# A change to a kernel

A Trainium2 kernel in raw Bass. Each change is traced through the code before it is run; then its result is given, and at the end why.

## The inputs

From the reference program:

~~~python
D_MODEL = 1024
BATCH = 1
SEQ = 256
DEPTH = 2
GRID_W = 64
CTX_LEN = 256
ROPE_BASE = 10000.0
LN_EPS = 1e-5
DEEPNORM_ALPHA = (2 * DEPTH) ** 0.25
DEEPNORM_BETA = (8 * DEPTH) ** -0.25
N_EVEN = (DEPTH + 1) // 2
N_ODD = DEPTH // 2
H_A = 4
DK_A = D_MODEL // 8
DV_A = D_MODEL // 8
CHUNK_A = 128
RET_EXP_FWD = 5.0
RET_EXP_BWD = 5.5
H_B = 4
DK_B = D_MODEL // 16
DV_B = D_MODEL // 8
GLA_RANK = 16
GLA_TAU = 16.0
CHUNK_B = 64
AB_SPLITS = (H_A * DK_A, H_A * DK_A, H_A * DV_A, H_A * DV_A,
             H_B * DK_B, H_B * DK_B, H_B * DV_B, H_B * DV_B, GLA_RANK, GLA_RANK)
AB_IN = sum(AB_SPLITS)
AB_OUT = H_A * DV_A + H_B * DV_B
H_C = 8
DH_C = D_MODEL // 16
DV_C = 2 * DH_C
Q_BLOCK = 128
C_SPLITS = (H_C * 2 * DH_C, H_C * 2 * DH_C, H_C * DV_C)
C_IN = sum(C_SPLITS)
C_OUT = H_C * DV_C
LAMBDA_STD = 0.1
N_GROUPS = 4
EXPERTS_PER_GROUP = 8
N_EXPERTS = N_GROUPS * EXPERTS_PER_GROUP
TOP_K_EXPERT = 2
D_EXPERT = D_MODEL // 2
MOE_BLOCK = 128
N_ODD_2 = DEPTH // 2
def setup_inputs(seed=0):
    out = dict(first_inputs(seed))
    for name, value in second_inputs(seed + 1).items():
        if name != "x":
            out[name + "_2"] = value
    return out
def setup_inputs(seed=0):
    import zlib
    import numpy as np
    out = dict(_drawn_inputs(seed))
    spreads = {}
    factors = {'ada_b': 7.418,
     'ln1_b': 3.44,
     'ln2_b': 3.356,
     'ab_w_lr_f': 7.678,
     'ab_b_lr_f': 24.279,
     'ab_w_lr_b': 6.684,
     'ab_b_lr_b': 8.0,
     'ab_gn_a': 8.0,
     'ab_gn_b': 8.0,
     'c_lq1': 7.359,
     'c_lk1': 6.981,
     'c_lq2': 8.0,
     'c_lk2': 6.637,
     'c_subln_g': 8.0,
     'moe_b_grp': 8.0,
     'moe_b_rexp': 8.0,
     'ctx_2': 4.907,
     'a_q_ln_g_2': 8.0,
     'a_kv_ln_g_2': 8.0,
     'a_w_uq_2': 2.962,
     'a_w_uk_2': 3.304,
     'a_q_norm_g_2': 8.0,
     'a_k_norm_g_2': 8.0,
     'b_conf_dw_b_2': 8.0,
     'b_conf_ln_g_2': 42.873,
     'b_conf_ln_b_2': 119.047,
     'norm2_g_2': 5.653}
    for name, (base, spread) in spreads.items():
        noise = np.random.default_rng([zlib.crc32(name.encode()), seed]).standard_normal(out[name].shape)
        drawn = base * np.exp(spread * noise) if base else spread * noise
        out[name] = jnp.asarray(drawn.astype(out[name].dtype))
    for name, factor in factors.items():
        out[name] = (out[name] * factor).astype(out[name].dtype)
    return out
~~~

## The kernel

This version passes the check below. Parts that the changes do not touch are left out, as marked.

~~~python
from contextlib import ExitStack
import math
import numpy as np
import concourse.bass as bass
from concourse import mybir
from concourse.alu_op_type import AluOpType as ALU
F32 = mybir.dt.float32
BF16 = mybir.dt.bfloat16
I32 = mybir.dt.int32
U32 = mybir.dt.uint32
ACT = mybir.ActivationFunctionType
AX_X = mybir.AxisListType.X
P = 128
D = 1024
# ... lines 15 to 21 left out
R = 6
SLOT = 2048
# ... lines 24 to 31 left out
S = 64
ZP = 4096
MOE_BUFFERS = (10240, 15104, 12288, 12544, 13568, 14080, 14592, 15240)
# ... lines 35 to 42 left out
def rope_tables(head, quarter):
    tok = np.arange(SEQ)
    inv = 10000.0 ** (-np.arange(quarter, dtype=np.float64) / quarter)
    row, col = (tok // 64)[:, None] * inv, (tok % 64)[:, None] * inv
    ang = np.concatenate([row, row, col, col], 1)
# ... lines 48 to 71 left out
def fourier_tables():
    n = np.arange(SEQ)
    a = 2 * np.pi * np.outer(n, n) / SEQ
    tokens = np.concatenate([np.cos(a), np.sin(a)], 1)
# ... lines 76 to 78 left out
    return (tokens.astype(np.float32).reshape(2, P, T).transpose(1, 0, 2).reshape(P, -1).copy(),
# ... lines 80 to 97 left out
def dims(ap, *free):
    return bass.AP(tensor=ap.tensor, offset=ap.offset, ap=[list(ap.ap[0])] + [list(f) for f in free])
def rows_to_all(ap_row, n):
    return bass.AP(tensor=ap_row.tensor, offset=ap_row.offset, ap=[[0, P], [1, n]])
# ... lines 102 to 105 left out
class Program:
    def __init__(self, nc, ctx, I, out):
        self.nc, self.I, self.out = nc, I, out
# ... lines 109 to 116 left out
        self.ring = sb("ring", R * SLOT)
# ... lines 118 to 123 left out
        self.stat = sb("stat", 512)
        self.pw = sb("pw", 64)
        self.arena = sb("arena", ARENA)
        self.ident = self.misc[:, 0:P]
        self.before = self.misc[:, P:2 * P]
# ... lines 129 to 141 left out
        self.sem = {n: count(n) for n in (
            "silu_done", "h_ready",
            "turned", "exp_done", "max_done",
            "proj_done", "x_taken", "stat_ready", "z_ready", "z_turned", "zT_ready", "first_part", "rest_ready",
            "second_part", "logits_done", "m_ready", "counted", "sums_in", "lam_exp", "exp_in", "exp_out", "x_normed", "x_unmixed", "row_scaled", "taps_turned", "taps_in", "gated", "conv_done", "vec_in", "bias_in", "x_in", "mods_in", "ada_bias", "ada_done", "ada_added", "ada_stored",
            "score_done", "gateup_done", "down_done", "mix_done", "aT_ready", "o_out", "o_done", "stored")}
        self.hands = [count(f"hand{i}") for i in range(34)]
        self.W = []
        self.sent = 0
        self.used = 0
        self.place = []
        self.slot_loads = [0] * R
        self.released = [(s, None, 0) for s in range(R)]
        self.mods = nc.dram_tensor("mods_scratch", (4 * 2 * 6 * D,), F32).ap()
        self.made = nc.dram_tensor("made_scratch", (MADE, D), F32).ap()
        self.ex = [{n: ctx.enter_context(nc.semaphore(f"ex{l}_{n}")) for n in (
            "picked", "gathered", "tokens", "used", "silu", "hidden", "turned", "hT", "made", "stored", "shifted", "tables")} for l in range(2)]
        self.spare_in = [[ctx.enter_context(nc.semaphore(f"spare{l}_in{m}")) for m in range(R)] for l in range(2)]
        self.over_in = [[ctx.enter_context(nc.semaphore(f"over{l}_in{m}")) for m in range(R)] for l in range(2)]
        self.rows_in = [ctx.enter_context(nc.semaphore(f"rows_in{t}")) for t in range(4)]
        self.cleared = ctx.enter_context(nc.semaphore("cleared"))
    def signals(self, *names):
        assert len(names) <= len(self.hands)
        S_ = dict(zip(names, self.hands))
        return S_, (lambda n, k: (S_[n].sem, S_[n].at(k))), (lambda n: (S_[n].up(), 1))
    def stage(self):
        for c in self.counts:
            c.base = c.total
# ... lines 170 to 189 left out
    def slot(self, i):
        self.assign(i + 1)
        _, k, n = self.W[i]
        s = self.place[i][0]
        return self.ring[:, s * SLOT:s * SLOT + k * n].rearrange("p (k n) -> p k n", k=k)
    def feed(self, sp):
        self.assign(len(self.W))
        while self.sent < len(self.place):
# ... lines 198 to 201 left out
            sp.dma_start(self.slot(i), self.W[i][0]).then_inc(self.loaded[s], 16)
# ... lines 203 to 212 left out
    def A(self, off, n):
        assert off + n <= ARENA, (off, n)
        return self.arena[:, off:off + n]
    def st_linear(self, lhsT, chunks, dest):
# ... lines 217 to 224 left out
        with self.stage() as block:
            @block.tensor
            def _(pe):
                g0 = 0
                for ci, (ns, tiles, ncols) in enumerate(chunks):
                    kts = sum(self.W[self.used + j][1] for j in range(ns))
                    kt = 0
                    for j in range(ns):
                        self.arrived(pe, self.used)
                        sl, kk = self.slot(self.used), self.W[self.used][1]
# ... lines 235 to 256 left out
            def _(act):
                for g, (ci, m, bank, on_act) in enumerate(groups):
                    if on_act:
                        act.wait_ge(self.pe_done.sem, self.pe_done.at(g + 1))
                        nc.scalar.activation(dest(ci, m), self.bank[bank][:, 0:chunks[ci][2]],
                                             ACT.Copy).then_inc(self.act_done.up(), 1)
# ... lines 263 to 283 left out
    def st_linear_hosting(self, lhsT, chunks, dest, rounds, unmix=None, tables=None, beside=None):
# ... lines 285 to 288 left out
        after, at = [], 0
# ... lines 290 to 297 left out
        with self.stage() as block:
            @block.tensor
            def _(pe):
                def ada(n, l, r, k):
# ... lines 302 to 304 left out
                    sl = self.slot(self.used)
# ... lines 306 to 314 left out
                for tiles in chunks:
# ... lines 316 to 318 left out
                    halves = [self.slot(a), self.slot(a + 1)]
# ... lines 320 to 340 left out
            def _(pool):
# ... lines 342 to 348 left out
                if tables is not None:
                    tables(pool)
                for n, (l, r) in enumerate(rounds):
# ... lines 352 to 354 left out
                    for j in range(4):
                        pool.dma_start(kept[32 * j:32 * j + 32, :], bass.AP(tensor=b.tensor, offset=b.offset + 2048 * r + 512 * j,
                                                                          ap=[[0, 32], [1, 512]])).then_inc(ada_bias.up(16), 16)
                    pool.wait_ge(ada_added.sem, ada_added.at(n + 1))
                    for v in range(2):
                        pool.dma_start(bass.AP(tensor=self.mods.tensor, offset=self.mods.offset + (2 * l + v) * 6 * D + 2048 * r,
# ... lines 361 to 363 left out
            def _(act):
                for g in range(0, len(groups), 2):
                    act.wait_ge(self.pe_done.sem, self.pe_done.at(g + 1))
                    nc.scalar.activation(dest(*groups[g]), self.bank[g % 6][:, :], ACT.Copy).then_inc(self.act_done.up(), 1)
# ... lines 368 to 392 left out
    def load_mod(self, sp, l, lo, hi, vecs):
        p = P // len(vecs)
        for half, v in enumerate(vecs):
            sp.dma_start(self.mod[p * half:p * half + p, lo * D:hi * D],
                         bass.AP(tensor=self.mods.tensor, offset=self.mods.offset + (2 * l + v) * 6 * D + lo * D,
# ... lines 398 to 401 left out
    def st_transpose(self, src, nt, put, prep=None, nb=KT, bw=P, scale=1.0):
# ... lines 403 to 406 left out
        with self.stage() as block:
# ... lines 408 to 422 left out
            def _(act):
                for n in range(0, len(groups), 2):
                    dst, bank = taken(act, n)
                    nc.scalar.activation(dst, bank, ACT.Copy, scale=scale)
# ... lines 427 to 477 left out
        V_, stat = self.nc.vector, self.stat
# ... lines 479 to 490 left out
    def st_start(self):
        nc, I = self.nc, self.I
# ... lines 493 to 495 left out
        with self.stage() as block:
            @block.tensor
            def _(pe):
# ... lines 499 to 501 left out
                for k in range(KT):
                    self.arrived(pe, self.used)
                    sl = self.slot(self.used)
# ... lines 505 to 518 left out
            def _(act):
                for v, src in enumerate(vecs):
                    act.dma_start(self.arena[8 * v:8 * v + 8, RAW:RAW + P],
                                  bass.AP(tensor=src.tensor, offset=src.offset, ap=[[P, KT], [1, P]])).then_inc(vec_in.up(16), 16)
# ... lines 523 to 556 left out
    def mixer_ab(self):
        nc, I, A, bank, actT, mod, stat, sm = self.nc, self.I, self.A, self.bank, self.actT, self.mod, self.stat, self.sem
        O, VA, G, LA, VB, LRT, QBT, QAT, TMP, GT = 0, 4096, 6144, 10240, 12288, 14336, 14848, 16896, 20992, 23040
# ... lines 560 to 566 left out
        S_, at, up = self.signals(*names)
# ... lines 568 to 575 left out
        def tables(pool):
# ... lines 577 to 583 left out
        self.st_linear_hosting(lambda m, k: actT[:, k * T + m * P:k * T + m * P + P], AB_CHUNKS, dest, AB_ROUNDS, tables=tables)
# ... lines 585 to 599 left out
        with self.stage() as block:
            @block.tensor
            def _(pe):
# ... lines 603 to 642 left out
                def make_states(p):
# ... lines 644 to 646 left out
                    for d in range(2):
                        for n in range(7):
                            c = order[d][n]
                            t, half = c // 2, c % 2
                            for h in range(2):
                                rows = slice(64 * half, 64 * half + 64)
                                mm = nc.tensor.matmul(
                                    bank[4 + 2 * d + half][64 * h:64 * h + 64, t * P:(t + 1) * P],
                                    self.arena[rows, KTOK[p] + d * T + t * P + 64 * h:KTOK[p] + d * T + t * P + 64 * h + 64],
                                    self.arena[rows, VB + t * 512 + (2 * p + h) * P:VB + t * 512 + (2 * p + h + 1) * P],
                                    start=True, stop=True)
                    mm.then_inc(*up("state_made"))
                def make_att(p):
                    pe.wait_ge(*at("exp_out", 8 * p + 8))
                    for h in range(2):
                        for d in range(2):
                            for t in range(4):
                                rows = slice(64 * h, 64 * h + 64)
                                mm = nc.tensor.matmul(bank[2 * h + d][:, t * P:(t + 1) * P],
                                                      self.arena[rows, KD[p] + d * T + t * P:KD[p] + d * T + (t + 1) * P],
                                                      self.arena[rows, QD[p] + d * T + t * P:QD[p] + d * T + (t + 1) * P], start=True, stop=True)
                            mm.then_inc(*up("att_made"))
                def combine(p, h, t, out):
                    rows = slice(64 * h, 64 * h + 64)
                    nc.tensor.matmul(out, att(p, t, h), A(VB + t * 512 + (2 * p + h) * P, P), start=True, stop=False, skip_group_check=True)
                    rest = [(half, d) for half in range(2) for d in range(2) if 2 * t + half != order[d][0]]
                    for i, (half, d) in enumerate(rest):
                        c = 2 * t + half
                        mm = nc.tensor.matmul(out[64 * half:64 * half + 64, :],
                                              self.arena[rows, QD[p] + d * T + c * 64:QD[p] + d * T + c * 64 + 64],
                                              states(p, d, c)[rows, :], start=False, stop=(i == len(rest) - 1), skip_group_check=True)
# ... lines 678 to 751 left out
            def _(sp):
                self.feed(sp)
                sp.wait_ge(self.pool_done.sem, self.pool_done.at(1))
                sp.dma_start(self.made[NE * S:MADE, :].rearrange("(p r) (h d) -> p (r h) d", p=P, h=2),
# ... lines 756 to 771 left out
            def _(act):
                def take_o(n, t, half):
                    act.wait_ge(*at("o_turned", n + 1))
                    nc.scalar.activation(dims(A(QAT + half * 2048 + t * P, 1), [T, 4], [1, P]), bank[n % 4][:, :], ACT.Copy).then_inc(*up("o_taken"))
# ... lines 776 to 785 left out
                def take_keys(p):
                    act.wait_ge(*at("decayed", 6 * p + 6))
                    for d in range(2):
                        act.wait_ge(*at("k_turned", 2 * p + d + 1))
                        nc.scalar.activation(A(KTOK[p] + d * T, T), bank[turn_bank[p][d]][:, :], ACT.Copy).then_inc(*up("k_taken"))
                def take_mix(h):
                    act.wait_ge(*at("mix_done", h + 1))
                    nc.scalar.activation(dims(A(O + h * P, 1), [D, 4], [1, P]), bank[6 + h % 2][:, :], ACT.Copy).then_inc(*up("mix_out"))
                act.wait_ge(*at("lr_done", 1))
                nc.scalar.activation(self.arena[0:32, LRT:LRT + 512], bank[7][0:32, :], ACT.Copy).then_inc(*up("lr_taken"))
                for t in range(4):
                    act.wait_ge(*at("qb_turned", t + 1))
                    nc.scalar.activation(dims(A(QBT + t * P, 1), [T, 4], [1, P]), bank[3 + t][:, :], ACT.Copy).then_inc(*up("qb_taken"))
# ... lines 799 to 819 left out
                for h in range(2):
                    act.wait_ge(*at("c_made", h + 1))
                    nc.scalar.activation(dims(A(O + 512 + h * P, 1), [D, 4], [1, P]), bank[4 + h][:, :], ACT.Copy).then_inc(*up("c_taken"))
# ... lines 823 to 825 left out
                for n, t in enumerate(last):
                    for g in range(2):
                        act.wait_ge(*at("tile_turned", 2 * n + g + 1))
                        nc.scalar.activation(self.put_for_mixed(t, g), dims(bank[2 * n + g][:, :], [P, 4], [1, P]),
                                             ACT.Copy)
            @block.vector
            def _(dve):
# ... lines 833 to 851 left out
                def take_att(p):
                    for n in range(4):
                        h, d = n // 2, n % 2
                        dve.wait_ge(*at("att_made", 4 * p + n + 1))
                        V_.copy_predicated(dims(actT[:, ATT[p] + h * P:], [256, 4], [1, P]),
                                           dims(A(GT + 640 + 256 * d, 1).bitcast(I32), [0, 4], [1, P]),
# ... lines 858 to 952 left out
    def pair_sources(self, layer, p):
        a, b = [self.pieces_of(lambda w: w[layer].rearrange("(h two) r c -> h two r c", two=2)[bass.ds(p, 1), i, :, :])
                for i in range(2)]
        return [piece for both in zip(b, a) for piece in both]
    def expert_sources(self, layer, e):
        return self.pieces_of(lambda w: w[layer][bass.ds(e, 1), :, :])
# ... lines 959 to 965 left out
    def moe(self, layer, nt):
        nc, I, A = self.nc, self.I, self.A
        Z = 0
        YS, RS, PK, XS, SG, HH, HT, TAB = MOE_BUFFERS
# ... lines 970 to 972 left out
        part = lambda i, t: A(ZP + 2048 * i, nt * 512).bitcast(BF16)[:, t * D:(t + 1) * D].rearrange("p (c k q) -> p c k q", c=2, q=P)
        L, GL, GM, GI, GF, GE, ES, EM, EI, EF = [W0 + 160 * i for i in range(10)]
        TMP, C1, V = W0 + 1600, W0 + 1900, W0 + 1950
        self.OV = W0 + 2000
        G2, B2, PROD = YS, XS, (SG, HH)
        X, bank, sm, stat = AX_X, self.bank, self.sem, self.stat
# ... lines 979 to 983 left out
        with self.stage() as block:
            @block.tensor
            def _(pe):
                first = self.used
                halves = [[self.slot(first + 2 * c + j) for j in range(2)] for c in range(2)]
# ... lines 989 to 1029 left out
            def _(sp):
# ... lines 1031 to 1033 left out
                for n in range(2):
                    src, k, _ = first_pair[R + 2 + n]
                    sp.dma_start(A(OVW + n * SLOT, SLOT).rearrange("p (k n) -> p k n", k=k), src).then_inc(self.spare_in[layer][2 + n], 16)
# ... lines 1037 to 1049 left out
            def _(act):
                def take_turned(t):
                    for g in range(2):
                        act.wait_ge(z_turned.sem, z_turned.at(2 * t + g + 1))
                        ins = nc.scalar.activation(dims(self.actT[:, 4 * g * T + P * t:], [T, 4], [1, P]), bank[4 + g][:, :], ACT.Copy)
                    ins.then_inc(zT_ready.up(), 1)
                def part_0(t):
                    act.wait_ge(z_ready.sem, z_ready.at(t + 1))
                    nc.scalar.activation(part(0, t), z_runs(t), ACT.Copy).then_inc(first_part.up(), 1)
                def part_1(t):
                    act.wait_ge(rest_ready.sem, rest_ready.at(t + 1))
                    nc.scalar.activation(part(1, t), z_runs(t), ACT.Copy).then_inc(second_part.up(), 1)
# ... lines 1062 to 1075 left out
            def _(dve):
# ... lines 1077 to 1122 left out
                for t in range(nt):
                    ins = V_.max(A(GM + 8 * t, 8), A(GL + 8 * t, 8))
                link(ins)
                for t in range(nt):
                    ins = V_.max_index(A(GI + 8 * t, 8).bitcast(U32), A(GM + 8 * t, 8), A(GL + 8 * t, 8))
                link(ins)
                V_.tensor_tensor(dims(A(GE, 1), [4, nt], [1, NG]), dims(A(L, 1), [36, nt], [1, NG]),
                                 dims(A(GM, 1), [8, nt], [0, NG]), ALU.subtract).then_inc(exp_in.up(), 1)
                link(V_.tensor_copy(A(GF, 8 * nt), A(GI, 8 * nt).bitcast(U32)))
# ... lines 1132 to 1141 left out
                for t in range(nt):
                    ins = V_.max_index(A(EI + 8 * t, 8).bitcast(U32), A(EM + 8 * t, 8), A(ES + 8 * t, 8))
                link(ins)
                V_.tensor_tensor(A(V, nt), dims(A(EM + 1, 1), [8, nt]), dims(A(EM, 1), [8, nt]), ALU.subtract).then_inc(exp_in.up(), 1)
                link(V_.tensor_copy(A(EF, 8 * nt), A(EI, 8 * nt).bitcast(U32)))
# ... lines 1147 to 1167 left out
        self.experts(layer, nt, lambda i: A(ZP + 2048 * i, nt * 512).bitcast(BF16),
                     dict(GI=GI, ES=ES, L=L, TMP=TMP, GM=GM, GF=GF, GE=GE, V=V, C1=C1))
        self.st_rows(layer, nt, GM, C1)
    def experts(self, layer, nt, part, at):
        nc, A, bank, sc = self.nc, self.A, self.bank, self.ex[layer]
        YS, RS, PK, XS, SG, HH, HT, _ = MOE_BUFFERS
        PAIRS, NOV = NE // 2, self.n_overflow(nt) // 2
        OFF, FIN, n_ob = self.OV + 32 * 4, self.OV + 32 * 5, 2 * NOV
# ... lines 1176 to 1178 left out
        rank = lambda e: A(RS, (NE + n_ob + 2) * nt)[:, bass.ds(e * nt, nt)]
        home = [self.place[start + m][0] for m in range(R)]
        earlier = [self.place[start + m][1] for m in range(R)]
        spare = [self.actT[:, 0:SLOT], self.actT[:, SLOT:2 * SLOT], A(OVW, SLOT), A(OVW + SLOT, SLOT), A(0, SLOT), A(SLOT, SLOT)]
        slot = lambda m: self.ring[:, home[m] * SLOT:(home[m] + 1) * SLOT] if m < R else spare[m - R]
        def blocks(eng):
            return eng.value_load(A(FIN, 1)[0:1, :].bitcast(I32), min_val=0, max_val=n_ob)
        def expert(eng, ob):
            return eng.value_load(A(FIN + 1, n_ob)[0:1, bass.ds(ob, 1)].bitcast(I32), min_val=0, max_val=NE - 1)
        with self.stage() as block:
            @block.tensor
            def _(pe):
# ... lines 1191 to 1193 left out
                    else:
                        pe.wait_ge(self.spare_in[layer][m - R], p * 16 + 16)
                def over_arrived(q, m):
                    pe.wait_ge(self.over_in[layer][m // 2], q * 32 + 32)
                def gather_pair():
                    for i in range(2):
                        mm = self.gather_slots(nt, part, pk(i), bank[2 + i])
                    mm.then_inc(sc["gathered"], 1)
                def pair(p, first, arrived):
                    pe.wait_ge(sc["tokens"], p + (first + 1))
                    for j in range(4):
                        arrived(p, 2 * j)
                        arrived(p, 2 * j + 1)
                        for k in range(4):
                            for i in range(2):
                                mm = self.gateup_tile(i, j, k, slot(2 * j + 1 - i), A(XS + 512 * i, 512))
                        mm.then_inc(sc["used"], 1)
                    pe.wait_ge(sc["picked"], p + (first + 2))
                    gather_pair()
                    pe.wait_ge(sc["hidden"], p + (first + 1))
                    for f in range(4):
                        mm = nc.tensor.transpose(bank[0][:, f * P:(f + 1) * P], A(HH + f * P, P), self.ident)
                    mm.then_inc(sc["turned"], 1)
                    pe.wait_ge(sc["hT"], p + (first + 1))
                    pe.wait_ge(sc["made"], p + (first + 1))
                    for j in range(2):
                        arrived(p, 8 + 2 * j)
                        arrived(p, 9 + 2 * j)
                        for half in range(2):
                            for f in range(2):
                                for i in range(2):
                                    w = slot(9 + 2 * j - i).rearrange("p (k n) -> p k n", k=2)
# ... lines 1226 to 1229 left out
                pe.wait_ge(sc["picked"], 1)
# ... lines 1231 to 1233 left out
                pe.wait_ge(sc["tables"], 1)
# ... lines 1235 to 1239 left out
            def _(sp):
                view = lambda m, k: slot(m).rearrange("p (k n) -> p k n", k=k)
# ... lines 1242 to 1259 left out
                sp.wait_ge(sc["tables"], 1)
# ... lines 1261 to 1265 left out
                            if m % 2 == 0:
                                sp.wait_ge(sc["used"], q * 6 + (6 * (PAIRS - 1) + m // 2 + 1))
                            sp.dma_start(view(m, k), src).then_inc(self.over_in[layer][m // 2], 16)
            @block.gpsimd
            def _(pool):
                pool.wait_ge(sc["tables"], 1)
                if layer == 0:
                    self.load_params(pool, [(A(G1, D), rows_to_all(self.I["ln2_g"][0], D)), (A(B1, D), rows_to_all(self.I["ln2_b"][0], D))])
                else:
                    self.load_context(pool)
            @block.scalar
            def _(act):
                def take_tokens():
                    for i in range(2):
                        ins = nc.scalar.activation(A(XS + 512 * i, 512), bank[2 + i][:, :], ACT.Copy)
                    ins.then_inc(sc["tokens"], 1)
                def pair(p, first):
                    act.wait_ge(sc["used"], p * 6 + (6 * first + 4))
                    nc.scalar.activation(A(SG, 512), bank[0][:, :], ACT.Silu).then_inc(sc["silu"], 1)
                    act.wait_ge(sc["turned"], p + (first + 1))
                    nc.scalar.activation(A(HT, 512), bank[0][:, :], ACT.Copy).then_inc(sc["hT"], 1)
                    act.wait_ge(sc["gathered"], p + (first + 2))
                    take_tokens()
                    if layer == 0:
                        act.wait_ge(sc["used"], p * 6 + (6 * first + 6))
                        act.wait_ge(sc["stored"], p * 16 + (16 * first + 16))
                        for half in range(2):
                            ins = nc.scalar.activation(A(YS + half * 512, 512), bank[4 + half][:, :], ACT.Copy)
                        ins.then_inc(sc["made"], 1)
                    act.wait_ge(sc["made"], p + (first + 2))
                    act.dma_start(self.made[bass.ds(p * P + first * P, P), :], A(YS, D)).then_inc(sc["stored"], 16)
                act.wait_ge(sc["gathered"], 1)
                take_tokens()
                with act.Fori(0, PAIRS) as p:
                    pair(p, 0)
                act.wait_ge(sc["stored"], 16 * PAIRS + 16)
                act.wait_ge(sc["tables"], 1)
                there = blocks(act)
                with act.Fori(0, NOV) as q:
                    with act.If(there > 2 * q):
                        pair(q, PAIRS)
                        act.wait_ge(sc["stored"], q * 16 + (16 * PAIRS + 32))
                        nc.scalar.activation(self.stat[:, 511:512], A(YS, 1), ACT.Copy)
            @block.vector
            def _(dve):
                link = self.linker(dve, self.dve_chain)
                V_ = nc.vector
                def picks(e):
                    for i in range(2):
                        ins = V_.tensor_tensor(by_tile(pk(i)), dims(self.iota, [0, nt], [1, S]), dims(rank(e + i), [1, nt], [0, S]),
                                               ALU.is_equal)
                    ins.then_inc(sc["picked"], 1)
                def pair(p, first):
                    dve.wait_ge(sc["gathered"], p + (first + 1))
                    picks(2 * p + (2 * first + 2))
                    dve.wait_ge(sc["silu"], p + (first + 1))
                    V_.tensor_tensor(A(HH, 512).rearrange("p (j f q) -> p j f q", f=2, q=P), self.by_rows(A(SG, 512)),
                                     self.by_rows(bank[1][:, :]), ALU.mult).then_inc(sc["hidden"], 1)
                    if layer:
                        dve.wait_ge(sc["used"], p * 6 + (6 * first + 6))
                        dve.wait_ge(sc["stored"], p * 16 + (16 * first + 16))
                        for half in range(2):
                            ins = V_.tensor_tensor(A(YS + half * 512, 512), bank[4 + half][:, :],
                                                   self.mod_row(5)[:, half * 512:half * 512 + 512], ALU.mult)
                        ins.then_inc(sc["made"], 1)
                picks(0)
                V_.memset(A(YS, 1), 0.0).then_inc(sc["made"], 1)
                V_.memset(A(YS + 1, 1), 0.0).then_inc(sc["stored"], 16)
# ... lines 1334 to 1339 left out
                self.row_tables(link, nt, at).then_inc(sc["tables"], 1)
                dve.wait_ge(sc["tables"], 1)
                pair(2, 0)
                with dve.Fori(0, n_ob) as ob:
                    e = expert(dve, ob)
                    V_.tensor_tensor(A(RS, (NE + n_ob + 2) * nt)[:, bass.ds(ob * nt + NE * nt, nt)], rank(e),
                                     dims(A(OFF, n_ob)[:, bass.ds(ob, 1)], [0, nt]), ALU.subtract).then_inc(sc["shifted"], 1)
                dve.wait_ge(sc["shifted"], n_ob)
# ... lines 1348 to 1359 left out
        A, V_ = self.A, self.nc.vector
# ... lines 1361 to 1366 left out
    def row_tables(self, link, nt, at):
        A, V_ = self.A, self.nc.vector
        RS = MOE_BUFFERS[1]
        NB, CUM = self.OV + 32, self.OV + 64
        GI, ES, ROW, ONE, BASE, IDX = at["GI"], at["ES"], at["L"], at["TMP"], at["GF"], at["GM"]
# ... lines 1372 to 1380 left out
        for r in range(2):
# ... lines 1382 to 1386 left out
            link(V_.tensor_reduce(A(IDX + 16 + nt * r, nt), by_token(ONE), AX_X, ALU.add))
        return V_.tensor_copy(A(IDX, 2 * nt).bitcast(U32), A(IDX + 16, 2 * nt))
    def rows_for_c(self, dve, link):
        A, V_ = self.A, self.nc.vector
# ... lines 1391 to 1395 left out
    def load_context(self, pool):
        I, A = self.I, self.A
        m = self.mods
        extra = lambda i: bass.AP(tensor=m.tensor, offset=m.offset + (2 * 2 + 1) * 6 * D + i * D, ap=[[0, P], [1, D]])
# ... lines 1400 to 1404 left out
    def context_for_mla(self, dve, link):
        A, V_ = self.A, self.nc.vector
        dve.wait_ge(self.params_in.sem, self.params_in.at(112))
        link(V_.scalar_tensor_tensor(A(G1, D), A(G1, D), 1.0, self.mod_row(4), ALU.add, ALU.mult))
        V_.scalar_tensor_tensor(self.mod_row(4), self.mod_row(1), 1.0, self.mod_row(4), ALU.add, ALU.mult)
        for t in range(2):
            self.rms_of(link, A(CTX[t], D), 8 + t).then_inc(self.sem["stat_ready"].up(), 1)
        for t in range(2):
            dve.wait_ge(self.pool_done.sem, self.pool_done.at(t + 1))
            link(V_.scalar_tensor_tensor(A(CTX[t], D), A(CTX[t], D), self.stat[:, 8 + t:9 + t], A(G1, D), ALU.mult, ALU.mult))
            V_.tensor_tensor(A(CTX[t], D), A(CTX[t], D), A(B1, D), ALU.add)
    def st_rows(self, layer, nt, IDX, C1):
        nc, I, A, bank, stat, sm = self.nc, self.I, self.A, self.bank, self.stat, self.sem
        row = lambda r, t: A(t * D if r == 0 else ZP + t * 2048 if nt == 2 else ZP + t * D, D)
        stat_ready, z_ready, z_turned, x_normed, row_scaled = (sm[n] for n in ("stat_ready", "z_ready", "z_turned", "x_normed", "row_scaled"))
        turns = list(range(4)) if layer == 0 else [2, 3, 0, 1]
        put = self.put_mixed if layer == 0 else self.put_pure
        source = lambda t: A(CTX[t - 2], D) if layer and t >= 2 else row(0, t)
        with self.stage() as block:
            @block.gpsimd
            def _(pool):
                def fetch(t):
                    for r in range(2):
                        pool.indirect_dma_start(row(r, t), None, self.made[:, :],
                                                bass.IndirectOffsetOnAxis(ap=A(IDX + nt * r + t, 1).bitcast(U32), axis=0)).then_inc(self.rows_in[t], 16)
                fetch(0)
                fetch(1)
                if layer:
                    self.load_params(pool, [
                        (A(MLA_GAIN, 384), rows_to_all(I["a_q_ln_g_2"][0], 384)), (A(MLA_GAIN + 384, 256), rows_to_all(I["a_kv_ln_g_2"][0], 256)),
                        (A(MLA_GAIN + 640, 96), rows_to_all(I["a_q_norm_g_2"][0], 96)), (A(MLA_GAIN + 736, 96), rows_to_all(I["a_k_norm_g_2"][0], 96)),
                        (A(MLA_ROPE, 128).rearrange("p (t n) -> p t n", t=2), I["k_rope_m"].rearrange("(t p) n -> p t n", p=P)),
                        (A(MLA_DFT, 1024), I["k_dft_tok"]), (A(MLA_DFT + 1024, 256), I["k_dft_ch"])])
                for t in range(nt):
                    self.power(pool, t, stat_ready.sem, stat_ready.at(t + 1))
                    if t + 2 < nt:
                        fetch(t + 2)
                if layer:
                    for t in range(nt):
                        self.power(pool, 4 + t, x_normed.sem, x_normed.at(t + 1))
            @block.tensor
            def _(pe):
                for n, t in enumerate(turns):
                    if t < nt:
                        pe.wait_ge(z_ready.sem, z_ready.at(t + 1))
                    for g in range(2):
                        for q in range(4):
                            k = 4 * g + q
# ... lines 1453 to 1455 left out
            def _(act):
                if layer == 0:
                    for t in range(nt):
                        act.wait_ge(self.rows_in[t], 32)
                        nc.scalar.activation(row(0, t), row(0, t), ACT.Copy, scale=A(C1 + t, 1)).then_inc(row_scaled.up(), 1)
                for n, t in enumerate(turns):
                    for g in range(2):
                        act.wait_ge(z_turned.sem, z_turned.at(2 * n + g + 1))
                        nc.scalar.activation(put(t, g), dims(bank[2 * n + g][:, :], [P, 4], [1, P]), ACT.Copy)
            @block.sync
            def _(sp):
                for t in range(nt):
                    sp.wait_ge(self.rows_in[t], 32 * (layer + 1))
                self.feed(sp)
            @block.vector
            def _(dve):
                link = self.linker(dve, self.dve_chain)
                V_ = nc.vector
                def add_rows(t):
                    x = self.x_tile(t)
                    if layer == 0:
                        dve.wait_ge(row_scaled.sem, row_scaled.at(t + 1))
                        link(V_.scalar_tensor_tensor(row(0, t), row(1, t), A(C1 + 8 + t, 1), row(0, t), ALU.mult, ALU.add))
                        link(V_.tensor_tensor(row(0, t), row(0, t), self.mod_row(5), ALU.mult))
                        link(V_.tensor_tensor(x, x, row(0, t), ALU.add))
                    else:
                        dve.wait_ge(self.rows_in[t], 64)
                        link(V_.scalar_tensor_tensor(x, row(0, t), A(C1 + t, 1), x, ALU.mult, ALU.add))
                        link(V_.scalar_tensor_tensor(x, row(1, t), A(C1 + 8 + t, 1), x, ALU.mult, ALU.add))
# ... lines 1485 to 1489 left out
                def modulate(t):
                    dve.wait_ge(self.pool_done.sem, self.pool_done.at(t + 1))
                    self.normed(link, row(0, t), t, t, self.mod_row(2), self.mod_row(3)).then_inc(z_ready.up(), 1)
# ... lines 1493 to 1496 left out
                def modulate_x(t):
                    dve.wait_ge(self.pool_done.sem, self.pool_done.at(nt + t + 1))
                    link(V_.scalar_tensor_tensor(row(0, t), self.x_tile(t), stat[:, 4 + t:5 + t], self.mod_row(4), ALU.mult, ALU.mult))
                    V_.tensor_tensor(row(0, t), row(0, t), self.mod_row(0), ALU.add).then_inc(z_ready.up(), 1)
# ... lines 1501 to 1513 left out
    def overflow_tables(self, link, nt):
        nc, A, V_ = self.nc, self.A, self.nc.vector
        n_ob = self.n_overflow(nt)
        CNT, NB, CUM, EID, OFF, FIN = [self.OV + 32 * i for i in range(6)]
# ... lines 1518 to 1532 left out
        V_.tensor_copy(A(FIN, 1).bitcast(I32), A(CUM + NE - 1, 1))
        V_.tensor_scalar(A(FIN + 1, n_ob).bitcast(I32), A(EID, n_ob), float(NE - 1), None, ALU.min)
# ... lines 1535 to 1545 left out
    def gateup_tile(self, i, j, k, piece, xs):
        kt = 4 * (j % 2) + k
        return self.nc.tensor.matmul(self.bank[j // 2][64 * i:64 * i + 64, :], xs[:, S * kt:S * kt + S],
                                     piece[:, k * DE:(k + 1) * DE], start=(kt == 0), stop=(kt == KT - 1))
    def st_attention(self, n, ncomp, operands, value, scale, dv, out_at, P0, lam=None, gain=None):
        nc, A, sm, bank, stat = self.nc, self.A, self.sem, self.bank, self.stat
        score_done, max_done, exp_done, mix_done, turned, aT_ready, o_done, o_out = (
            sm[k] for k in ("score_done", "max_done", "exp_done", "mix_done", "turned", "aT_ready", "o_done", "o_out"))
# ... lines 1554 to 1559 left out
        with self.stage() as block:
            @block.tensor
            def _(pe):
# ... lines 1563 to 1569 left out
                def turn(i):
# ... lines 1571 to 1575 left out
                    mm.then_inc(turned.up(), 1)
# ... lines 1577 to 1594 left out
            def _(dve):
# ... lines 1596 to 1605 left out
                def mix(i):
                    dve.wait_ge(exp_done.sem, exp_done.at(i + 1))
                    if i >= 2:
                        dve.wait_ge(turned.sem, turned.at(i - 1))
# ... lines 1610 to 1663 left out
            def _(act):
                def exps(i):
                    act.wait_ge(max_done.sem, max_done.at(i + 1))
                    if i >= 2:
                        act.wait_ge(mix_done.sem, mix_done.at(i - 1))
                        act.wait_ge(turned.sem, turned.at(i - 1))
# ... lines 1670 to 1673 left out
                def take_turned(i):
                    act.wait_ge(turned.sem, turned.at(i + 1))
                    if i >= 2:
                        act.wait_ge(o_done.sem, o_done.at(i - 1))
                    nc.scalar.activation(aT(i), bank[4 + i % 2][:, :], ACT.Copy).then_inc(aT_ready.up(), 1)
                def take_out(i):
                    act.wait_ge(o_done.sem, o_done.at(i + 1))
                    nc.scalar.activation(out_at(i), bank[6 + i % 2][:, 0:dv], ACT.Copy,
# ... lines 1682 to 1690 left out
    def mixer_c(self):
        nc, I, A = self.nc, self.I, self.A
# ... lines 1693 to 1696 left out
        TMP, TABLE = O, XX + 2048
# ... lines 1698 to 1730 left out
        def operands(i, c):
            h, t = i // 2, i % 2
            rows = slice(64 * c, 64 * c + 64)
            return (self.arena[rows, QT + h * SEQ + t * P:QT + h * SEQ + (t + 1) * P], self.arena[rows, KTT + h * T:KTT + (h + 1) * T])
# ... lines 1735 to 1737 left out
    def mixer_mla(self):
        nc, I, A, bank, actT, stat, sm = self.nc, self.I, self.A, self.bank, self.actT, self.stat, self.sem
# ... lines 1740 to 1748 left out
        S_, at, up = self.signals(*names)
        four = (0, 1, 6, 7)
        q_bank = lambda t, c: bank[four[2 * t + c]]
        rows = slice(0, 96)
        with self.stage() as block:
            @block.tensor
            def _(pe):
                def weights(n):
                    for k in range(n):
                        self.arrived(pe, self.used + k)
                    out = [self.slot(self.used + k) for k in range(n)]
# ... lines 1760 to 1813 left out
                for n in range(12):
# ... lines 1815 to 1818 left out
                    for q in range(4):
                        mm = nc.tensor.transpose(to[rows, q * P:(q + 1) * P], A(src + 768 * t + 96 * (4 * g + q), 96), self.ident)
# ... lines 1821 to 1834 left out
            def _(act):
                for t in range(2):
                    act.wait_ge(*at("uf_made", t + 1))
                    nc.scalar.activation(A(UF + 512 * t, 512), bank[6 + t][:, :], ACT.Copy).then_inc(*up("uf_taken"))
                for n in range(6):
                    act.wait_ge(*at("c_turned", n + 1))
                    to, k = (dims(A(CQT + n * P, 1), [SEQ, 3], [1, P]), 3) if n < 2 else (dims(A(CKT + (n - 2) * P, 1), [T, 2], [1, P]), 2)
                    nc.scalar.activation(to, dims(bank[n][:, :], [P, k], [1, P]), ACT.Copy).then_inc(*up("c_taken"))
# ... lines 1843 to 1849 left out
                for t in range(4):
                    act.wait_ge(*at("v_made", t + 1))
                    nc.scalar.activation(A(VM + 512 * t, 512), bank[four[t]][:, :], ACT.Copy).then_inc(*up("v_taken"))
                for g in range(4):
                    act.wait_ge(*at("f_made", g + 1))
                    nc.scalar.activation(A(FT + 512 * g, 512), bank[2 + g][:, :], ACT.Copy).then_inc(*up("f_taken"))
                for g in range(4):
                    act.wait_ge(*at("w_made", g + 1))
                    nc.scalar.activation(actT[:, (4 + g) * T:(4 + g) * T + SEQ], bank[four[g]][:, 0:SEQ], ACT.Copy).then_inc(*up("w_taken"))
                for n in range(12):
                    act.wait_ge(*at("heads_turned", n + 1))
                    t, g = (n // 2, n % 2) if n < 4 else ((n - 4) // 2, n % 2)
                    to = dims(self.arena[rows, QT + 4 * g * SEQ + t * P:], [SEQ, 4], [1, P]) if n < 4 else \
                        dims(self.arena[rows, KTT + 4 * g * T + t * P:], [T, 4], [1, P])
                    nc.scalar.activation(to, dims((bank[2 + n % 4] if n < 4 or n >= 8 else bank[four[n - 4]])[rows, :], [P, 4], [1, P]),
                                         ACT.Copy).then_inc(*up("heads_taken"))
# ... lines 1866 to 1947 left out
        S_, at, up = self.signals("turned", "taken")
        acc = lambda t, c: bank[2 + 2 * t + c]
        turn_to = lambda t, h: bank[(6, 7, 0, 1)[2 * t + h]]
        with self.stage() as block:
            @block.tensor
            def _(pe):
                for t in range(2):
                    for q in range(4):
                        mm = nc.tensor.transpose(bank[t][:, q * P:(q + 1) * P], A(O + 512 * t + q * P, P), self.ident)
                    mm.then_inc(*up("turned"))
# ... lines 1958 to 1984 left out
            def _(act):
                for t in range(2):
                    act.wait_ge(*at("turned", t + 1))
                    nc.scalar.activation(self.put_pure(t, 0), dims(bank[t][:, :], [P, 4], [1, P]), ACT.Copy).then_inc(*up("taken"))
# ... lines 1989 to 2005 left out
        V_, stat, sm = self.nc.vector, self.stat, self.sem
# ... lines 2007 to 2044 left out
        I, H = self.I, 256
# ... lines 2046 to 2052 left out
    def ffn(self, l, then_row):
        nc, I, A, bank, sm = self.nc, self.I, self.A, self.bank, self.sem
        SG, H = 2048, 3072
# ... lines 2056 to 2059 left out
        with self.stage() as block:
# ... lines 2061 to 2106 left out
            def _(sp):
                self.feed(sp)
                if then_row is None:
                    for t in range(2):
                        for c in range(2):
                            sp.wait_ge(sm["x_taken"].sem, sm["x_taken"].at(2 * t + c + 1))
                            sp.dma_start(self.out[0][t * P:(t + 1) * P, 512 * c:512 * c + 512],
                                         self.x_tile(t)[:, 512 * c:512 * c + 512]).then_inc(sm["stored"].up(16), 16)
                    sp.wait_ge(sm["stored"].sem, sm["stored"].at(64))
# ... lines 2116 to 2153 left out
    def mixer_conv(self):
        nc, I, A, bank, actT, sm = self.nc, self.I, self.A, self.bank, self.actT, self.sem
# ... lines 2156 to 2159 left out
        S_, at, up = self.signals(*names)
# ... lines 2161 to 2166 left out
        rows = [("b_conf_dw_2", 31), ("b_sc_dw_2", 3), ("b_conf_dw_b_2", 1), ("b_conf_ln_g_2", 1), ("b_conf_ln_b_2", 1)]
        with self.stage() as block:
# ... lines 2169 to 2245 left out
            def _(act):
                def take(j):
                    act.wait_ge(*at("in_done", j + 1))
                    nc.scalar.activation(A(U + 512 * j, 512), bank[j % 6][:, :], ACT.Sigmoid if j in (2, 3) else ACT.Copy).then_inc(*up("in_taken"))
# ... lines 2250 to 2252 left out
                def silu(b):
# ... lines 2254 to 2328 left out
        I = self.I
# ... lines 2330 to 2364 left out
    I = {n: nc.dram_tensor(n, a.shape, mybir.dt.from_np(a.dtype), kind="ExternalInput").ap() for n, a in arrays.items()}
# ... lines 2366 to 2369 left out
~~~

## The check

Each version is built for the chip and then run in the instruction-level simulator with its race detector on. The run must end, and the outputs must be finite and agree with the reference within bounds. A version can fail by a data race, a semaphore race, a deadlock, NaN or inf, wrong values, a read of memory that it has not written, or a refusal by the build. The simulator fills memory that was never written with NaN and refuses most reads of bytes that still belong to an earlier tile. The race detector takes semaphore waits and drains, with what follows from them, as order. Queue order serves between TensorE's matmuls and transposes, except in the row-tile case below; on another engine it does not order a compute instruction's write after an earlier compute instruction's read, whatever the distance. It also counts as data races, when nothing orders them, two engines on one PSUM bank and 32-partition quadrant, reads included; two matmuls from different row tiles of one tiling mode into one bank and quadrant; and two Pool instructions in which different Q7 cores both read or both write the same 16 partitions, the cores being counted from each operand's start partition. A wait on an engine's compute instruction covers its earlier compute instructions. Most reads of SBUF or PSUM bytes last written under another tensor's name are refused, padding included.

## Change 1, to the kernel above

~~~diff
--- before.py
+++ after.py
@@ -1201,12 +1201,13 @@
                     mm.then_inc(sc["gathered"], 1)
                 def pair(p, first, arrived):
                     pe.wait_ge(sc["tokens"], p + (first + 1))
+                    sel = pe.value_load(A(self.OV - 400 + 128, 16)[0:1, bass.ds(p, 1)].bitcast(I32), min_val=0, max_val=1)
                     for j in range(4):
                         arrived(p, 2 * j)
                         arrived(p, 2 * j + 1)
                         for k in range(4):
                             for i in range(2):
-                                mm = self.gateup_tile(i, j, k, slot(2 * j + 1 - i), A(XS + 512 * i, 512))
+                                mm = self.gateup_tile(i, j, k, (A(0, 2 * SLOT)[:, bass.ds(sel * SLOT, SLOT)] if j == 3 and i == 0 else slot(2 * j + 1 - i)), A(XS + 512 * i, 512))
                         mm.then_inc(sc["used"], 1)
                     pe.wait_ge(sc["picked"], p + (first + 2))
                     gather_pair()
~~~

### Trace

1. The diff, in order.
   - Hunk line 1: PE's `pair` gains `sel = pe.value_load(A(self.OV - 400 + 128, 16)[0:1, bass.ds(p, 1)].bitcast(I32), min_val=0, max_val=1)`, one word of the arena per trip.
   - Hunk line 2: for `j == 3 and i == 0` the moving operand `slot(2 * j + 1 - i)` becomes `A(0, 2 * SLOT)[:, bass.ds(sel * SLOT, SLOT)]`.
   - Semaphores, PSUM banks and shapes stay as they were.

2. Address of the new word. `self.OV = W0 + 2000`, so OV - 400 + 128 = W0 + 1728. `TMP, C1, V = W0 + 1600, W0 + 1900, W0 + 1950`, so the word is TMP + 128 and the 16 words end at TMP + 143, below C1. With p from 0 to 15 the index stays inside 16. In the overflow loop p is q, also small.

3. Who writes TMP + 128 to TMP + 143? No printed line writes an int32 selector there, and the change adds no writer. `experts` receives `TMP=TMP`, and `row_tables` takes it as `ONE`. The write sizes are in lines left out (1372 to 1386 and the router's). If `ONE` covers nt * NE = 128 words, it ends right before TMP + 128. The router may use up to 300 words of TMP. The word therefore holds scratch left by the router or by an earlier stage of the arena, or nothing at all. A float 0.0 reads as integer 0. A float 1.0 reads as 0x3f800000, outside 0 to 1. Which it is cannot be settled from the printed lines, so an out-of-range or unwritten read is possible but not shown.

4. Which buffer was read before? R = 6. For j = 3, i = 0 the index is 2 * 3 + 1 - 0 = 7, and `slot(7)` is `spare[1]`, `self.actT[:, SLOT:2 * SLOT]`. For i = 1 the index is 6, `spare[0]`, unchanged.

5. Which buffer is read now? sel = 0 gives arena words 0 to 2047, which is `spare[4]`, piece m = 10. sel = 1 gives words 2048 to 4095, `spare[5]`, piece m = 11. In this same `pair`, pieces 10 and 11 are read by the second half: `arrived(p, 8 + 2 * j)` and `arrived(p, 9 + 2 * j)` with j = 1 wait for m = 10 and 11. They are down-projection weights. The gate/up product for i = 0, kt 4 to 7, would thus use the wrong weights whatever sel is.

6. Is the shape legal? SLOT = 2048 columns, and `gateup_tile` takes `piece[:, k * DE:(k + 1) * DE]` with DE = 512 for k 0 to 3, ending at 2048. With sel at most 1 the slice ends at 4096, inside `A(0, 2 * SLOT)`. The moving operand is 128 x 512 from SBUF and its output goes to bank 1, rows 0 to 63, as before. No refusal appears here.

7. Which waits stand before the new read? At j = 3 PE has called `arrived(p, 0)` to `arrived(p, 7)`. For m at or above R the wait is `pe.wait_ge(self.spare_in[layer][m - R], p * 16 + 16)`, so `spare_in` 0 and 1 have been reached. The fills of pieces 10 and 11 count on `spare_in` 4 and 5, and those waits come later, after `gather_pair` and the transposes.

8. Trip p = 0: the load into `A(0, SLOT)` must complete for `spare_in[layer][4]` to reach 16, and PE reads the destination before that wait. Do `tokens`, `picked` or `gathered` order it? They come from ACT, DVE and PE, and none waits on `spare_in` 4. Trip p = 1: the fill must follow the previous pair's use of pieces 10 and 11 and ends at 32; PE at j = 3 has only observed 32 on `spare_in` 0 and 1. Trip p = 15 repeats this with 256. The Trainium skill's page on DMA states that only a transfer's full completion count says its data has landed and that DMAs are not ordered with one another, so the waits for pieces 6 and 7 give nothing for 10 or 11.

9. Could the queue order of the sync engine close it? Lines 1242 to 1259 are left out. Even if pieces 6 and 7 are issued first, issue order is not completion. The DMA write and the PE read of the same 2048 columns stay unordered on every trip where sel is in range.

10. Other neighbours: `sc["used"]` counts are unchanged, so no wait loses its increment and no cycle forms. A possible DVE write to TMP during `row_tables` may also meet the new load, but its extent is unseen.

11. Weighing. The wrong weights would give F, but only if the run got that far. An odd bit pattern in the selector word would give G, which rests on unseen contents. With sel at 0 or 1, the read of piece 10 or 11 ahead of its arrival is unordered on every schedule, starting in the first pair. The forecast is a data race, with a bad selector read as the main alternative.

Verdict before the run: it fails with a data race (chance of passing: 2 in 100).

### Result

The version failed with a data race.

~~~text
RaceCondition: Single-core race (core 0)
READ(arena) without proper synchronization with prior op WRITE(arena) that updates spare0_in4 to 16, but this READ only waited on spare0_in4 >= 0. The prior op is SDMA packets on HWDGE queue of SP (qSPDynamicHW) engines 0,1,2,3,4,5,6,7,8,9,10,11,12,13,14,15 (#96 on engine 0).
Prior Instruction I-3265 :  SP DMACopy out=[dt.float32@arena_set:[[24192, 128], [1, 2048]]] in=[dt.float32@moe_w_down_set+786432:[[2048, 128], [1, 2048]]] queue=qSPDynamicHW mode=Copy oob_is_err=True cce_op=AluOpType.bypass single_packet=False ant_dge_precooked=True  update:S[spare0_in4]+=16
Current Instruction I-2680 :  PE Matmult out=[dt.float32@bank1_set:[[512, 64], [1, 512]]] in=[dt.float32@arena_set:R[PE_tmp_2678][[24192, 128], [1, 512]], dt.float32@arena_set+12800:[[24192, 128], [1, 64]]] start_tensor_calc=False stop_tensor_calc=False tile_size=(128, 64) tile_position=(0, 0) 
~~~

## Why change 1 failed

Another version passed the same check. Against the failing version (the hunks that bear on the fault; 6 others are left out):

~~~diff
--- before.py
+++ after.py
@@ -1201,13 +1201,12 @@
                     mm.then_inc(sc["gathered"], 1)
                 def pair(p, first, arrived):
                     pe.wait_ge(sc["tokens"], p + (first + 1))
-                    sel = pe.value_load(A(self.OV - 400 + 128, 16)[0:1, bass.ds(p, 1)].bitcast(I32), min_val=0, max_val=1)
                     for j in range(4):
                         arrived(p, 2 * j)
                         arrived(p, 2 * j + 1)
                         for k in range(4):
                             for i in range(2):
-                                mm = self.gateup_tile(i, j, k, (A(0, 2 * SLOT)[:, bass.ds(sel * SLOT, SLOT)] if j == 3 and i == 0 else slot(2 * j + 1 - i)), A(XS + 512 * i, 512))
+                                mm = self.gateup_tile(i, j, k, slot(2 * j + 1 - i), A(XS + 512 * i, 512))
                         mm.then_inc(sc["used"], 1)
                     pe.wait_ge(sc["picked"], p + (first + 2))
                     gather_pair()
~~~

The failing read is the new operand `A(0, 2 * SLOT)[:, bass.ds(sel * SLOT, SLOT)]` at `j == 3 and i == 0`. `A(0, SLOT)` is `spare[4]`, piece 10. The message's write covers 2048 arena columns from offset 0, comes from `moe_w_down_set` and updates `spare0_in4`.

I-2680 writes bank1. Its stationary operand at 12800 equals XS 12544 + 64 * 4, so j = 3, i = 0, kt = 4. At that point PE has called `arrived` for pieces 0 to 7 only. The wait on `spare0_in4` belongs to `arrived(p, 8 + 2 * j)` with j = 1, further down in `pair`. The message accordingly credits the read with `spare0_in4 >= 0`, while the DMA raises it to 16. Likely `sel` was 0.

The rule is in the message, and the DMA page states it too: data has landed only after the full completion count.

The repair puts back `slot(2 * j + 1 - i)`, here `slot(7)`, whose `arrived(p, 7)` precedes it, and drops `sel`. That is a cure. In the passing kernel the down product reads the same arena words, protected by the wait for piece 10.

A chip would be harmed too: PE could read words still being filled, and once landed they are down-projection weights used as gate/up weights, giving wrong values (not run).

The trace in hindsight. Steps 5, 7 and 8 decided it: piece 10 lies at arena 0, and its wait comes after the j = 3 read. The message confirms `spare_in` 4, the SP DMA and the first-trip count of 16.

Step 3 rested on left-out lines for the selector's contents. The run was stopped by the race, so the contents stay unprinted; the operand's overlap with piece 10 makes 0 likely. Step 10's doubt about a DVE write to TMP meeting the new load is not settled, but the passing version has no such load. Step 9 rested on left-out sync lines, yet its point holds, since the completion count alone shows landing. Step 5's wrong weights were a second fault, absent from the passing version.

To carry over. When a change redirects a matmul operand to another buffer of a rotating weight set, find which piece fills that buffer and check that its own arrival wait stands before the read; waits for pieces issued before it, or DMA issue order, do not cover it.
